# A change to a kernel

A Trainium2 kernel in raw Bass. Each change is traced through the code before it is run; then its result is given, and at the end why.

## The inputs

From the reference program:

~~~python
D_MODEL = 1024
BATCH = 1
SEQ = 1024
DEPTH = 1
DEC_BATCH = 8
DEC_SEQ = 1
PAST_LEN = 8192
PAGE_SIZE = 128
MIX_W = D_MODEL // 2
CHUNK = 128
A_GROUPS = 4
CONV_B = 3
POOL_WINDOWS = (2, 4, 8, 16)
POOL_CTX = 15
CONV_D = 31
N_BRANCH = 4
N_GROUPS_MOE = 4
EXPERTS_PER_GROUP = 8
N_EXPERTS = N_GROUPS_MOE * EXPERTS_PER_GROUP
TOP_K = 2
D_EXPERT = D_MODEL // 4
MOE_BLOCK = 128
EPS = 1e-6
D_IN = 2 * MIX_W + 3 * MIX_W + MIX_W + 2 * MIX_W + N_BRANCH * D_MODEL
SPLITS = (MIX_W, 2 * MIX_W, 3 * MIX_W, 4 * MIX_W, 5 * MIX_W, 6 * MIX_W, 7 * MIX_W, 8 * MIX_W)
kernel_name = 'hybrid_gmlp_conv_pool_conformer_hmoe_step'
~~~

The reference program's inputs, by name, type and shape:

~~~text
x_prompt: float32 [1, 1024, 1024]
x_sample: float32 [8, 1, 1024]
state_conv_b: float32 [1, 8, 2, 512]
state_pool: float32 [1, 8, 15, 512]
state_conv_d: float32 [1, 8, 30, 512]
c_prompt: float32 [1, 1024]
c_sample: float32 [8, 1024]
w_mod: float32 [1, 1024, 6144]
b_mod: float32 [1, 6144]
norm1_g: float32 [1, 1024]
norm2_g: float32 [1, 1024]
w_in: float32 [1, 1024, 8192]
a_ln_g: float32 [1, 512]
a_ln_b: float32 [1, 512]
a_ws: float32 [1, 4, 128, 128]
a_bs: float32 [1, 4, 128]
conv_b_w: float32 [1, 3, 512]
pool_w: float32 [1, 4, 128, 128]
pool_scale: float32 [1, 512]
conv_d_w: float32 [1, 31, 512]
conv_d_b: float32 [1, 512]
d_ln_g: float32 [1, 512]
d_ln_b: float32 [1, 512]
w_branch: float32 [1, 4, 512, 1024]
w_out: float32 [1, 1024, 1024]
w_rg: float32 [1, 1024, 4]
b_rg: float32 [1, 4]
w_re: float32 [1, 1024, 32]
b_re: float32 [1, 32]
w_eg: float32 [1, 32, 1024, 256]
w_eu: float32 [1, 32, 1024, 256]
w_ed: float32 [1, 32, 256, 1024]
final_g: float32 [1024]
~~~

## The kernel

This version passes the check below. Parts that the changes do not touch are left out, as marked.

~~~python
from contextlib import ExitStack
import numpy as np
import concourse.bass as bass
from concourse import mybir
F32 = mybir.dt.float32
F32R = mybir.dt.float32r
I32 = mybir.dt.int32
U32 = mybir.dt.uint32
ALU = mybir.AluOpType
ACT = mybir.ActivationFunctionType
AXX = mybir.AxisListType.X
P = 128
D = 1024
KD = D // P
LP = 1024
NS = 8
T = LP + NS
NT = 3
TT = T // NT
W = 512
KW = W // P
NV = 1 + NS
CD = 31
PC = 15
EPS = 1e-6
SLAB = 2 * D
TILES = LP // P + 1
NE = 32
NG = 4
FE = 256
BLOCKS = 50
MIN_BLOCKS = 18
NPAIR = 24
GUW = KD * 2 * FE
WB = 4
YB = 6
EW = GUW + 2 * D
GLW = CD - 1 + T
SW = T + 32
MIX_PAIRS = {"D": 4, "A": 2, "B": 6, "C": 2}
N_GROUPS = 2 * (sum(MIX_PAIRS.values()) + 4 * KD)
# ... lines 42 to 45 left out
def columns():
    at, where = 0, {}
    for name, n in (("ident", P), ("ones", P), ("cT", KD * 32),
                    ("cbw", 3 * KW), ("cdw", KW * CD), ("cdb", KW), ("dlg", KW), ("dlb", KW), ("pscale", KW),
                    ("ws00", KW), ("bs00", KW), ("st_b", KW * NS * 2), ("poolw", KW * P), ("inv", KW * PC),
                    ("modT", 16 * NV), ("psums", KW * NS), ("dsums", KW * NS), ("stats", 16),
                    ("tail_b", KW * 10), ("tail_p", KW * 23), ("smp", 2 * NS)):
        where[name] = (at, at + n)
        at += n
    return where, at
COLS, SMALL = columns()
LOADED = COLS["modT"][0]
def early_columns():
    at, where = 0, {}
    for name, n in (("wv", KD * W), ("st_d", KW * NS * (CD - 1)), ("st_p", KW * NS * PC), ("alg", W),
                    ("alb", W), ("aws", KW * P), ("abs", KW * P), ("vs", W)):
        where[name] = (at, at + n)
        at += n
    return where, at
ECOLS, _ = early_columns()
EARLY_LOADED = ECOLS["vs"][0]
def routing_columns():
    at, where = 0, {}
    for name, n in (("tri", P), ("iota", NE), ("thr", TILES), ("blocks", BLOCKS), ("after", BLOCKS), ("places", P),
                    ("pair", NPAIR), ("sign", NPAIR),
                    ("tokens", TILES), ("br", NG + NE), ("wr", KD * (NG + NE))):
        where[name] = (at, at + n)
        at += n
    return where, at
R3, R3W = routing_columns()
BE = 150
class Steps:
    def __init__(self, eng, sem):
        self.eng, self.sem, self.n = eng, sem, 0
    def link(self, ins):
        ins.then_inc(self.sem, 1)
        self.n = self.n + 1
        self.eng.wait_ge(self.sem, self.n)
    def loop(self, i, first, per):
        self.base, self.first, self.per = self.n, first, per
        self.n = (i - first) * per + self.base
    def done(self, turns):
        self.n = self.base + turns * self.per
def evacuated(q):
    n = (6 if q % 2 == 0 else 4) + q // 2
    if q >= Q0["C"]:
        n += min(2, (q - Q0["C"]) // 2)
        if q % 2:
            n += min(2, (q - Q0["C"] + 1) // 2)
    return n
def build(nc, A, O):
    ctx = ExitStack()
    with ctx:
        def sem(name):
            return ctx.enter_context(nc.semaphore(name))
        def tensor(name, shape, dtype=F32, where=ctx):
            return where.enter_context(nc.sbuf_tensor(name, shape, dtype))
        sm = tensor("sm", [P, SMALL])
        wts = tensor("wts", [P, 2, TILES])
# ... lines 105 to 108 left out
            we = tensor("we", [P, WB, EW], F32, c3)
            xg = tensor("xg", [P, 2, D], F32, c3)
            xgT = tensor("xgT", [P, 2, KD, P], F32, c3)
# ... lines 112 to 114 left out
            hmT = tensor("hmT", [P, 2, P], F32, c3)
            yb = tensor("yb", [P, 2, D], F32, c3)
            g2r = tensor("g2r", [P, 2, D], F32, c3)
            fg = tensor("fg", [P, D], F32, c3)
            x1 = tensor("x1", [P, YB, D], F32, c3)
            cs = tensor("cs", [P, 8], F32, c3)
        def area(name, width, *holders):
            out = []
            for tensors in holders:
                with ExitStack() as held:
                    out += [tensor(*t, held) for t in tensors]
            tensor(name, [P, width])
            return out
# ... lines 128 to 142 left out
        S = tensor("S", [P, 3 * SW])
        zeros = tensor("zeros", [P, 512])
        m, m_lo = area("area_m", KD * T, [("m", [P, KD * T], F32)], [("m_lo", [P, KD, T], F32R)])
        ps = ctx.enter_context(nc.psum_tensor("ps", [P, 8, 512], F32))
        def c(name):
            a, b = COLS[name]
            return sm[:, a:b]
        def e(name):
            a, b = ECOLS[name]
            return m[:, a:b]
# ... lines 153 to 158 left out
        ident, ones = c("ident"), c("ones")
# ... lines 160 to 192 left out
        def sbf(n, off=0, width=T):
            return S[:, n * SW + off:n * SW + off + width]
        def ln_row(n):
            return G[:, (n % KW) * T:(n % KW + 1) * T]
        def three(ap):
            return ap.rearrange("p (a t) -> p a t", a=NT)
        def pset(s):
            return ps[:, 3 * s:3 * s + 3, 0:TT]
# ... lines 201 to 281 left out
        xg_in = [sem("xg_in0"), sem("xg_in1")]
        we_in = [sem("we_in%d" % j) for j in range(WB)]
        wd_in = [sem("wd_in%d" % j) for j in range(WB)]
        turned = sem("turned")
        xgT_done = sem("xgT_done")
        gu_prod = sem("gu_prod")
        silu_done = sem("silu_done")
        hm_done = sem("hm_done")
        hm_turned = sem("hm_turned")
        hmT_done = sem("hmT_done")
        y_prod = sem("y_prod")
        y_copied = sem("y_copied")
        y_out = [sem("y_out0"), sem("y_out1")]
        gathers = sem("gathers")
        fg_in, g2_in = sem("fg_in"), sem("g2_in")
        y12_in = [sem("y12_in%d" % j) for j in range(TILES)]
        x1_in = [sem("x1_in%d" % j) for j in range(YB)]
        y1_scaled = sem("y1_scaled")
        c_sq_in, c_sq = sem("c_sq_in"), sem("c_sq")
        c_var, c_rstd = sem("c_var"), sem("c_rstd")
        c_normed, c_done = sem("c_normed"), sem("c_done")
        out_st = [sem("out_st%d" % j) for j in range(YB)]
        y12 = we[:, :, :].rearrange("p a n -> p (a n)").rearrange("p (t c n) -> p t c n", c=2, n=D)
        modd = nc.dram_tensor("mod_scratch", (2, P, 512), F32).ap()
        x1d = nc.dram_tensor("x1_scratch", (T, D), F32).ap()
        h2d = nc.dram_tensor("h2_scratch", (T, D), F32).ap()
        yd = nc.dram_tensor("y_scratch", (BLOCKS * P, D), F32).ap()
        def tile_rows(t):
            return (t * P, P) if t < TILES - 1 else (LP, NS)
        def r(name):
            a, b = R3[name]
            return r3[:, a:b]
        def send(sp, t):
            at, n = tile_rows(t)
            sp.wait_ge(c_done, t + 1)
            sp.dma_start(O["y"][at:at + n, :], x1[0:n, t % YB, :]).then_inc(out_st[t % YB], 16)
        def load_x1(sp, t):
            at, n = tile_rows(t)
            sp.dma_start(x1[0:n, t % YB, :], x1d[at:at + n, :]).then_inc(x1_in[t % YB], 16)
        def load_rows(sp, dst, dst_s, vec, done):
            by_vector = modd.rearrange("s (j v) n -> s v j n", v=32)
            halves = slice(2 * (vec % 2), 2 * (vec % 2) + 2)
            two_ = lambda ap: ap.rearrange("p (a n) -> p a n", a=2)
            if dst is not None:
                sp.dma_start(two_(dst), by_vector[vec // 2, 0, halves, :].partition_broadcast(P)).then_inc(done, 16)
            if dst_s is not None:
                sp.dma_start(two_(dst_s), by_vector[vec // 2, 1:NV, halves, :]).then_inc(done, 16)
        def pooled_in(ch):
            return 2 if ch % 2 == 0 else 1
        block = ctx.enter_context(nc.Block())
        @block.sync
        def _(sp):
            sp.dma_start(sm[:, 0:LOADED], A["small"]).then_inc(small_in, 16)
            def load_slab(j):
                sp.dma_start(slab[j], A["w_mod"][j]).then_inc(slab_in[j if j < 8 else j % 4], 16)
# ... lines 337 to 391 left out
            def load_wo(k):
                if k >= 3:
                    for a in range(2):
                        sp.wait_ge(wo_lo_done[a], (k - 1 - a) // 2)
                sp.dma_start(wo_raw[k % 3], A["w_out"][:, k, :]).then_inc(wo_in[k % 3], 16)
            def load_x(t):
                at, n = tile_rows(t)
                sp.dma_start(xt[0:n, t % 2, :], A["x_tok"][at:at + n, :]).then_inc(xt_in[t % 2], 16)
# ... lines 400 to 418 left out
            for t in range(TILES):
                at, n = tile_rows(t)
                sp.wait_ge(x1_done, t + 1)
                sp.dma_start(x1d[at:at + n, :], xt[0:n, t % 2, :]).then_inc(x1_out[t % 2], 16)
                sp.wait_ge(h2_done, t + 1)
                sp.dma_start(h2d[at:at + n, :], h2[0:n, t % 2, :]).then_inc(h2_out[t % 2], 16)
# ... lines 425 to 435 left out
            def load_experts(b, place, wait):
                ex = sp.value_load(block_e[0:1, bass.ds(b, 1)], min_val=0, max_val=NE - 1)
                if wait:
                    sp.wait_ge(gu_prod, b - 3)
                sp.dma_start(we[:, place, 0:GUW], A["w_exp"][bass.ds(ex, 1), :, 0:GUW].rearrange("o p n -> (o p) n")
                             ).then_inc(we_in[place], 16)
                if wait:
                    sp.wait_ge(y_prod, b - 3)
                sp.dma_start(we[:, place, GUW:], A["w_exp"][bass.ds(ex, 1), :, GUW:].rearrange("o p n -> (o p) n")
                             ).then_inc(wd_in[place], 16)
            for b in range(WB):
                if b == 2:
                    sp.wait_ge(gathers, 2)
                    sp.wait_ge(blocks_done, 2)
                load_experts(b, b, False)
            rest = sp.value_load(block_e[0:1, BLOCKS:BLOCKS + 1], min_val=0, max_val=NPAIR - 1)
            with sp.Fori(0, NPAIR // 2 - 1) as j:
                for pair in range(2):
                    with sp.If(2 * j + pair + 2 < rest + 1):
                        for s in range(2):
                            load_experts(4 * j + 4 + 2 * pair + s, 2 * pair + s, True)
            sp.wait_ge(y_zero, 16 * 2 * (BLOCKS - MIN_BLOCKS))
            load_rows(sp, g2r[:, 0, :], g2r[0:NS, 1, :], 3, g2_in)
            sp.dma_start(fg[:, :], A["final_g"]).then_inc(fg_in, 16)
            for t in range(YB):
                load_x1(sp, t)
            for t in range(TILES):
                send(sp, t)
                if t >= 1 and t + YB - 1 < TILES:
                    sp.wait_ge(out_st[t - 1], 16)
                    load_x1(sp, t + YB - 1)
            for j in range(YB):
                sp.wait_ge(out_st[j], 16 * (2 if j + YB < TILES else 1))
            sp.wait_ge(stored, 16 * 7)
        @block.tensor
        def _(pe):
            pe.wait_ge(small_in, 16)
            def mod_slab(j):
                pe.wait_ge(slab_in[j if j < 8 else j % 4], 16 if j < 8 else 16 * (j // 4))
                k = j % KD
                for q in range(4):
                    mmi = pe.matmul(ps[32 * q:32 * q + 32, 7 if j // KD == 2 else 6, :], cT[:, k, :],
                                    slab[j][:, q * 512:(q + 1) * 512], start=(k == 0), stop=(k == KD - 1))
                mmi.then_inc(slab_used, 1)
            for j in range(8):
                mod_slab(j)
                if j == 2:
                    pe.wait_ge(sq_added, KD - 1)
                    for t in range(TILES):
                        at, n = tile_rows(t)
                        mmi = pe.matmul(ps[0:n, 0, t:t + 1], sbf(2, at, n), ones[:, 0:1], start=True, stop=True)
                    mmi.then_inc(sq_prod, 1)
# ... lines 488 to 515 left out
            def group(q, s, before, rh, rl, nk):
                pe.wait_ge(hi_done, q + 1)
                pe.wait_ge(lo_done, q + 1)
                pe.wait_ge(evac[s], before)
                for k in range(nk):
                    for x, (w, rr) in enumerate(((w_hi, rh), (w_hi, rl), (w_lo, rh))):
                        for a in range(NT):
                            mmi = pe.matmul(ps[:, 3 * s + a, 0:TT], w[:, s, k, :], rr[:, k, a, :],
                                            start=(k == 0 and x == 0), stop=(k == nk - 1 and x == 2))
                mmi.then_inc(grp, 1)
            def pairs_of(name, first=0):
                q0 = Q0[name]
                gates = name[0] == "g"
                with pe.Fori(first, MIX_PAIRS.get(name, KD)) as i:
                    group(q0 + 2 * i, 0, evacuated(q0) + i, h3h, h3l, KD)
                    if gates:
                        pe.wait_ge(y_done, KW * (1 + "ABCD".index(name[1])))
                        group(q0 + 2 * i + 1, 1, evacuated(q0 + 1) + i, yh3, yl3, KW)
                    else:
                        group(q0 + 2 * i + 1, 1, evacuated(q0 + 1) + i, h3h, h3l, KD)
# ... lines 536 to 553 left out
            def pool_mix(ch):
                s = ch % 2
                pe.wait_ge(pooled, ch + 1)
                for a in range(NT):
                    mmi = pe.matmul(ps[:, 3 * s + a, 0:TT], poolw[:, ch, :],
                                    sbf(pooled_in(ch), PC + a * TT, TT), start=True, stop=True)
                mmi.then_inc(pool_prod, 1)
            def ln_sums(which):
                pe.wait_ge(evac[1], evacuated(Q0["C"] + 1 + 2 * which) - 1)
                for ch in range(KW):
                    if which == 1:
                        pe.wait_ge(ln_sq, ch + 1)
                    elif ch == 0:
                        pe.wait_ge(ln_in, 1)
                    for a in range(NT):
                        rhs = dc[:, ch, a * TT:(a + 1) * TT] if which == 0 else ln_row(ch + 1)[:, a * TT:(a + 1) * TT]
                        mmi = pe.matmul(ps[:, 3 + a, 0:TT], ones, rhs, start=(ch == 0), stop=(ch == KW - 1))
                    mmi.then_inc(ln_prod, 1)
# ... lines 572 to 604 left out
            def turn_h2(t):
                at, n = tile_rows(t)
                pe.wait_ge(h2_done, t + 1)
                if t:
                    pe.wait_ge(h2T_done, t)
                for k in range(KD):
                    mmi = pe.transpose(ps[:, 4 + k // 4, (k % 4) * P:(k % 4) * P + n],
                                       h2[0:n, t % 2, k * P:(k + 1) * P], ident[0:n, 0:n])
                mmi.then_inc(h2_turned, 1)
            def logits(t):
                at, n = tile_rows(t)
                pe.wait_ge(h2T_done, t + 1)
                if t:
                    pe.wait_ge(logit_read, t)
                else:
                    pe.wait_ge(r3_in, 16)
                for k in range(KD):
                    mmi = pe.matmul(ps[0:n, 6, 0:36], h2T[:, k, 0:n], r("wr").rearrange("p (k n) -> p k n", k=KD)[:, k, :],
                                    start=(k == 0), stop=(k == KD - 1))
                mmi.then_inc(logit_prod, 1)
            MS = MK[:, 2, :].rearrange("p (t e) -> p t e", t=TILES)
            def ranks(t):
                pe.wait_ge(mask_done, min(t + 1, TILES))
                for u in range(min(t + 1, TILES)):
                    mmi = pe.matmul(ps[:, 7, t * NE:(t + 1) * NE], r("tri") if u == t else ones, MS[:, u, :],
                                    start=(u == 0), stop=(u == min(t, TILES - 1)))
                return mmi
# ... lines 632 to 654 left out
            def turn(i, s, first=False):
                b = 2 * i + s
                pe.wait_ge(xg_in[s], 16 * (i + 1))
                if not first:
                    pe.wait_ge(xgT_done, b)
                for k in range(KD):
                    mmi = pe.transpose(ps[:, k // 4, (k % 4) * P:(k % 4 + 1) * P], xg[:, s, k * P:(k + 1) * P], ident)
                mmi.then_inc(turned, 1)
            def turn_hidden(b):
                pe.wait_ge(hm_done, b + 1)
                for f in range(2):
                    mmi = pe.transpose(ps[:, 4, f * P:(f + 1) * P], hm[:, f * P:(f + 1) * P], ident)
                mmi.then_inc(hm_turned, 1)
            def gate_up(b, s, place, loads):
                pe.wait_ge(we_in[place], 16 * loads)
                pe.wait_ge(xgT_done, b + 1)
                wv = we[:, place, 0:KD * 2 * FE].rearrange("p (k n) -> p k n", k=KD)
                for k in range(KD):
                    mmi = pe.matmul(ps[:, 2 + s, :], xgT[:, s, k, :], wv[:, k, :], start=(k == 0), stop=(k == KD - 1))
                mmi.then_inc(gu_prod, 1)
            def down(b, place, loaded, first=False):
                pe.wait_ge(wd_in[place], loaded)
                pe.wait_ge(hmT_done, b + 1)
                if not first:
                    pe.wait_ge(y_copied, b)
                wv = we[:, place, KD * 2 * FE:].rearrange("p (f n) -> p f n", f=2)
                for a in range(2):
                    for f in range(2):
                        mmi = pe.matmul(ps[:, 5 + a, :], hmT[:, f, :], wv[:, f, a * 512:(a + 1) * 512],
                                        start=(f == 0), stop=(f == 1))
                mmi.then_inc(y_prod, 1)
# ... lines 686 to 692 left out
            with pe.Fori(0, NPAIR // 2) as j:
                for p in range(2):
                    i = 2 * j + 1 + p
                    with pe.If(i < rest + 1):
                        for s in range(2):
                            b, place = 4 * j + 2 + 2 * p + s, (2 + 2 * p + s) % WB
                            turn(i + s, 1 - s)
                            turn_hidden(b - 1)
                            gate_up(b, s, place, j + 1 + p)
                            down(b - 1, (place - 1) % WB, 16 * j + 16 + 16 * (p if s else 0))
            turn_hidden(2 * rest + 1)
            with pe.If(odd > 0):
                down(2 * rest + 1, 1, 8 * rest + 16)
            with pe.If(odd < 1):
                down(2 * rest + 1, 3, 8 * rest + 8)
        @block.scalar
        def _(act):
            act.wait_ge(x_in, 16)
            act.wait_ge(small_in, 16)
            for k in range(KD):
                if k >= 2:
                    act.wait_ge(sq_added, max(1, k - 2))
                act.activation(sbf(k % 2), xT[:, k, :], ACT.Square).then_inc(sq_ready, 1)
            act.wait_ge(rstd_in, 1)
            act.activation(st[:, 0:TILES], st[:, 0:TILES], ACT.Sqrt).then_inc(rstd_ready, 1)
            act.wait_ge(wv_in, 16)
            for a in range(2):
                half = slice(a * KD * W // 2, (a + 1) * KD * W // 2)
                act.activation(y_hi[:, half], e("wv")[:, half], ACT.Copy).then_inc(wv_hi, 1)
            act.wait_ge(h_f32, 1)
            act.activation(h_hi[:, :, LP:T], h_f[:, :, LP:T], ACT.Copy).then_inc(h_hi_done, 1)
            for k in range(KD):
                act.activation(h_hi[:, k, 0:LP], xT[:, k, 0:LP], ACT.Identity, bias=modT[:, k, 0:1],
                               scale=modT[:, 8 + k, 0:1]).then_inc(h_hi_done, 1)
            def split_hi(pr, s, wait=True):
                act.wait_ge(raw_in, 16 * (pr + 1))
                if wait:
                    act.wait_ge(grp, 2 * pr + s - 1)
                act.activation(w_hi[:, s, :, :].rearrange("p k n -> p (k n)"), raw[:, s, :], ACT.Copy
                               ).then_inc(hi_done, 1)
            for t in range(TILES):
# ... lines 734 to 740 left out
                act.activation(sbf(s, 0, W)[0:n], ps[0:n, 3 * s, :], ACT.Gelu_apprx_tanh,
                               accum_out=st[0:n, 4 * s:4 * s + 1]).then_inc(evac[s], 1)
                act.wait_ge(v_dve, 2 * t + 1)
                act.activation(sbf(2, 0, W)[0:n], sbf(s, 0, W)[0:n], ACT.Square,
                               accum_out=st[0:n, 4 * s + 1:4 * s + 2]).then_inc(v_act, 1)
                act.wait_ge(v_dve, 2 * t + 2)
                act.activation(st[0:n, 4 * s + 2:4 * s + 3], st[0:n, 4 * s + 2:4 * s + 3], ACT.Sqrt).then_inc(v_act, 1)
# ... lines 748 to 766 left out
            def merged_hi(j):
                act.wait_ge(m_ready, j + 1)
                act.activation(m_hi[:, bass.ds(j, 1), :].rearrange("p o t -> p (o t)"),
                               mm[:, bass.ds(j, 1), :].rearrange("p o t -> p (o t)"), ACT.Copy).then_inc(m_hi_done, 1)
            def gates(name, between=None):
                q0 = Q0[name]
                def pair(i, more=True):
                    act.wait_ge(grp, q0 + 2 * i + 1)
                    act.wait_ge(evac[1], evacuated(q0 + 1) + i)
                    act.activation(three(sbf(0)), pset(0), ACT.Sigmoid).then_inc(evac[0], 1)
                    if more:
                        split_hi(q0 // 2 + i + 1, 0)
                        act.wait_ge(grp, q0 + 2 * i + 2)
                        split_hi(q0 // 2 + i + 1, 1)
# ... lines 781 to 795 left out
            for j in range(3 * KW):
                q, s = Q0["B"] + j, j % 2
                act.wait_ge(grp, q + 1)
                if j % 3 == 0:
                    act.wait_ge(evac[(q - 2) % 2] if j else evac[1], evacuated(q - 2) + 1 if j else evacuated(q - 1) + 1)
                    act.activation(three(sbf(0)), pset(s), ACT.Copy).then_inc(evac[s], 1)
                split_hi(q // 2 + 1, s)
            gates("gB")
            for ch in range(KW):
# ... lines 805 to 808 left out
                else:
                    act.wait_ge(gap_zero, 1)
                act.activation(three(sbf(0, PC)), pset(s), ACT.Copy).then_inc(evac[s], 1)
                split_hi(q // 2 + 1, s)
                if ch == 1:
                    for j in range(KW):
                        act.wait_ge(ln_mean, j + 1)
                        act.activation(ln_row(j + 1), dc[:, j, :], ACT.Square).then_inc(ln_sq, 1)
            act.wait_ge(ln_rstd, 1)
            act.activation(ln_row(1), ln_row(1), ACT.Sqrt).then_inc(ln_rstd, 1)
            def silus():
                for ch in range(KW):
                    act.wait_ge(ln_norm, ch + 1)
                    act.activation(dc[:, ch, :], dc[:, ch, :], ACT.Silu, bias=c("dlb")[:, ch:ch + 1],
                                   scale=c("dlg")[:, ch:ch + 1]).then_inc(ln_y, 1)
            gates("gC", silus)
            act.wait_ge(ln_y, KW)
            act.wait_ge(grp, Q0["gD"])
            for ch in range(KW):
                act.activation(yh[:, ch, :], dc[:, ch, :], ACT.Copy).then_inc(ln_y, 1)
            gates("gD")
            act.wait_ge(grp, N_GROUPS - 1)
            for k in range(KD):
                if k == 2:
                    merged_hi(KD - 1)
                act.wait_ge(wo_in[k % 3], 16 * (k // 3 + 1))
                act.activation(wo_hi[:, k, :], wo_raw[k % 3], ACT.Copy).then_inc(wo_hi_done, 1)
            def normalise(t):
                n, s = tile_rows(t)[1], t % 2
                act.wait_ge(x1_done, t + 1)
                act.activation(sq[0:n, :], xt[0:n, s, :], ACT.Square, accum_out=rt[0:n, 140:141]).then_inc(x1_sq, 1)
                act.wait_ge(x1_var, t + 1)
                act.activation(rt[0:n, 141:142], rt[0:n, 141:142], ACT.Sqrt).then_inc(x1_rstd, 1)
            def h2_columns(t):
                n = tile_rows(t)[1]
                act.wait_ge(h2_turned, t + 1)
                if t:
                    act.wait_ge(logit_prod, t)
                act.activation(h2T[:, :, 0:n].rearrange("p (a k) n -> p a k n", a=2),
                               ps[:, 4:6, :].rearrange("p a (k n) -> p a k n", k=4)[:, :, :, 0:n], ACT.Copy
                               ).then_inc(h2T_done, 1)
            def exponentials(t):
                n = tile_rows(t)[1]
                act.wait_ge(gexp_in, t + 1)
                act.activation(rt[0:n, 60:64], rt[0:n, 0:4], ACT.Exp, bias=rt[0:n, 142:143],
                               accum_out=rt[0:n, 143:144]).then_inc(gexp_done, 1)
                act.wait_ge(eexp_in, t + 1)
                act.activation(rt[0:n, 145:146], rt[0:n, 144:145], ACT.Exp).then_inc(eexp_done, 1)
# ... lines 857 to 867 left out
            def columns_out(b, s, used=True):
                act.wait_ge(turned, b + 1)
                if used:
                    act.wait_ge(gu_prod, b - 1)
                act.activation(xgT[:, s, :, :].rearrange("p (a k) n -> p a (k n)", a=2), ps[:, 0:2, :], ACT.Copy
                               ).then_inc(xgT_done, 1)
            def silu(b, s, used=True):
                act.wait_ge(gu_prod, b + 1)
                if used:
                    act.wait_ge(hm_done, b)
                act.activation(sg[:, :], ps[:, 2 + s, 0:FE], ACT.Silu).then_inc(silu_done, 1)
            def store(b, s):
                act.wait_ge(y_copied, b + 1)
                act.dma_start(yd[bass.ds(b * P, P), :], yb[:, s, :]).then_inc(y_out[s], 16)
            columns_out(0, 0, False)
            columns_out(1, 1, False)
            silu(0, 0, False)
            columns_out(2, 0)
            silu(1, 1)
            store(0, 0)
            with act.Fori(1, NPAIR) as i:
                with act.If(i < rest + 1):
                    for s in range(2):
                        columns_out(2 * i + s + 1, 1 - s)
                        silu(2 * i + s, s)
                        store(2 * i + s - 1, 1 - s)
            store(2 * rest + 1, 1)
            act.wait_ge(y_out[0], 16 * rest + 16)
            act.wait_ge(y_out[1], 16 * rest + 16)
            def scale_y1(t):
                n = tile_rows(t)[1]
                act.wait_ge(y12_in[t], 32)
                act.activation(y12[0:n, t, 0, :], y12[0:n, t, 0, :], ACT.Copy, scale=wts[0:n, 0, t:t + 1]
                               ).then_inc(y1_scaled, 1)
            scale_y1(0)
            for t in range(TILES + 1):
                if t + 1 < TILES:
                    scale_y1(t + 1)
                if t < TILES:
                    n, j = tile_rows(t)[1], t % YB
                    act.wait_ge(c_sq_in, t + 1)
                    act.activation(y12[0:n, t, 0, :], x1[0:n, j, :], ACT.Square, accum_out=cs[0:n, 2 * (t % 2):2 * (t % 2) + 1]
                                   ).then_inc(c_sq, 1)
                if t:
                    n, v = tile_rows(t - 1)[1], 2 * ((t - 1) % 2) + 1
                    act.wait_ge(c_var, t)
                    act.activation(cs[0:n, v:v + 1], cs[0:n, v:v + 1], ACT.Sqrt).then_inc(c_rstd, 1)
                    act.wait_ge(c_rstd, t)
                    x = x1[0:n, (t - 1) % YB, :]
                    act.activation(x, x, ACT.Copy, scale=cs[0:n, v:v + 1]).then_inc(c_normed, 1)
        @block.gpsimd
        def _(pool):
            pool.memset(zeros[:, :], 0.0).then_inc(zeros_ready, 1)
            for a in range(2):
                half = slice(a * KD * W // 2, (a + 1) * KD * W // 2)
                pool.wait_ge(wv_hi, a + 1)
                pool.tensor_tensor(y_lo[:, half], e("wv")[:, half], y_hi[:, half].bitcast(F32), ALU.subtract
                                   ).then_inc(wv_lo, 1)
            for k in range(1, KD, 2):
                pool.wait_ge(h_f32, k + 2)
                pool.wait_ge(h_hi_done, k + 2)
                pool.tensor_tensor(h_lo[:, k, :], h_f[:, k, :], h_hi[:, k, :].bitcast(F32), ALU.subtract
                                   ).then_inc(h_lo_done[1], 1)
            pool.wait_ge(early_in, 16)
            pool.affine_select(out=aws, in_=aws, compare_op=ALU.is_ge, fill=0.0, base=0,
                               pattern=[[0, KW], [1, P]], channel_multiplier=-1).then_inc(masked, 1)
            def split_lo(pr, s, wait=True):
                pool.wait_ge(raw_in, 16 * (pr + 1))
                pool.wait_ge(hi_done, 2 * pr + s + 1)
                if wait:
                    pool.wait_ge(grp, 2 * pr + s - 1)
                pool.tensor_tensor(w_lo[:, s, :, :].rearrange("p k n -> p (k n)"), raw[:, s, :],
                                   w_hi[:, s, :, :].rearrange("p k n -> p (k n)").bitcast(F32), ALU.subtract
                                   ).then_inc(lo_done, 1)
# ... lines 942 to 954 left out
            def gather(i, s, used=True):
                b = 2 * i + s
                if used:
                    pool.wait_ge(turned, b - 1)
                pool.tensor_copy(idx[:, s:s + 1], table[:, bass.ds(b, 1)]).then_inc(idx_done, 1)
                pool.wait_ge(idx_done, b + 1)
                pool.sem_inc(gathers, 1)
                pool.indirect_dma_start(
                    xg[:, s, :], None, h2d, bass.IndirectOffsetOnAxis(ap=idx[:, s:s + 1].bitcast(U32), axis=0)
                ).then_inc(xg_in[s], 16)
            gather(0, 0, False)
            gather(0, 1, False)
            gather(1, 0)
            pool.wait_ge(blocks_done, 2)
            rest = pool.value_load(block_e[0:1, BLOCKS:BLOCKS + 1], min_val=0, max_val=NPAIR - 1)
            with pool.Fori(1, NPAIR) as i:
                with pool.If(i < rest + 1):
                    gather(i, 1)
                    gather(i + 1, 0)
            pool.wait_ge(y_out[0], 16 * rest + 16)
            pool.wait_ge(y_out[1], 16 * rest + 16)
            pool.sem_inc(gathers, 1)
            for t in range(TILES):
                n = tile_rows(t)[1]
                for ch in range(2):
                    j = ch * TILES + t
                    pool.indirect_dma_start(
                        y12[0:n, t, ch, :], None, yd,
                        bass.IndirectOffsetOnAxis(ap=slots[0:n, j:j + 1].bitcast(U32), axis=0)
                    ).then_inc(y12_in[t], 16)
            pool.wait_ge(fg_in, 16)
            for t in range(TILES):
                n, x = tile_rows(t)[1], x1[0:tile_rows(t)[1], t % YB, :]
                pool.wait_ge(c_normed, t + 1)
                pool.tensor_tensor(x, x, fg[0:n, :], ALU.mult).then_inc(c_done, 1)
        @block.vector
        def _(dve):
            steps = Steps(dve, dve_step)
            link = steps.link
            SUB, ADD, MUL = ALU.subtract, ALU.add, ALU.mult
            tt, ts, stt, cp = dve.tensor_tensor, dve.tensor_scalar, dve.scalar_tensor_tensor, dve.tensor_copy
            for k in range(1, KD):
                dve.wait_ge(sq_ready, k + 1)
                if k > 1:
                    dve.wait_ge(sq_added, k - 1)
                tt(sbf(2), sbf(0 if k == 1 else 2), sbf(k % 2), ADD).then_inc(sq_added, 1)
            dve.wait_ge(sq_prod, 1)
            link(dve.memset(st[:, 0:TILES], 1.0))
            link(ts(st[:, 0:TILES - 1], ps[:, 0, 0:TILES - 1], 1.0 / D, EPS, MUL, ADD))
            ts(st[0:NS, TILES - 1:TILES], ps[0:NS, 0, TILES - 1:TILES], 1.0 / D, EPS, MUL, ADD).then_inc(evac[0], 1)
            dve.wait_ge(evac[0], 1)
            dve.reciprocal(st[:, 0:TILES], st[:, 0:TILES]).then_inc(rstd_in, 1)
            dve.wait_ge(rstd_row, 1)
            tt(xT[:, :, LP:T], xT[:, :, LP:T], ps[:, 5, 0:NS].unsqueeze(1).to_broadcast([P, KD, NS]), MUL).then_inc(scaled, 1)
            for k in range(KD):
                tt(xT[:, k, 0:LP].rearrange("p (a n) -> p a n", a=2), xT[:, k, 0:LP].rearrange("p (a n) -> p a n", a=2),
                   ps[:, 3:5, :], MUL).then_inc(scaled, 1)
            def modulation(s, scale):
                R, at = mod_rows[s], slice(scale, scale + 64)
                link(tt(R, ps[:, 7 if s == 2 else 6, :], mod_const[:, s, :], ADD))
                if scale >= 0:
                    link(stt(R[at], R[at], 1.0, mod_const[at, 3, :], ADD, MUL))
                dve.engine_nop().then_inc(mod_ready, 1)
# ... lines 1018 to 1028 left out
            for k in range(KD):
                hk = h_f[:, k, :]
                ts(hk[:, 0:LP], xT[:, k, 0:LP], modT[:, 8 + k, 0:1], modT[:, k, 0:1], MUL, ADD).then_inc(h_f32, 1)
                if k % 2:
                    dve.wait_ge(h_f32, k + 1)
# ... lines 1034 to 1037 left out
            for t in range(TILES):
# ... lines 1039 to 1041 left out
                link(ts(w[:, 3:4], w[:, 0:1], -1.0 / W, None, MUL))
                ts(v, v, w[:, 3:4], None, ADD).then_inc(v_dve, 1)
                dve.wait_ge(v_act, 2 * t + 1)
                link(ts(w[:, 2:3], w[:, 1:2], 1.0 / W, EPS, MUL, ADD))
# ... lines 1046 to 1067 left out
            def split_y(ch, src):
                link(cp(yh[:, ch, :], src))
                tt(yl[:, ch, :], src, yh[:, ch, :].bitcast(F32), SUB).then_inc(y_done, 1)
# ... lines 1071 to 1085 left out
            def tap(ch, l):
                link(stt(dc[:, ch, 0:LP], gl[:, ch, bass.ds(l, LP)], cdw[:, ch, bass.ds(l, 1)], dc[:, ch, 0:LP],
                         MUL, ADD))
            def first_tap(ch):
                link(ts(dc[:, ch, 0:LP], gl[:, ch, 0:LP], cdw[:, ch, 0:1], c("cdb")[:, ch:ch + 1], MUL, ADD))
                link(stt(dc[:, ch, LP:T], gl[:, ch, GLW - NS:GLW], cdw[:, ch, CD - 1:CD], dsums[:, ch, :], MUL, ADD))
                link(ts(dc[:, ch, LP:T], dc[:, ch, LP:T], c("cdb")[:, ch:ch + 1], None, ADD))
# ... lines 1093 to 1107 left out
            def merged_lo(j):
                dve.wait_ge(m_hi_done, j + 1)
                one = lambda ap: ap[:, bass.ds(j, 1), :].rearrange("p o t -> p (o t)")
                tt(one(m_lo), one(mm), one(m_hi).bitcast(F32), SUB).then_inc(m_lo_done, 1)
            def gates(name, chunks=(), between=None):
                for ch in chunks:
                    first_tap(ch)
# ... lines 1115 to 1166 left out
            dve.wait_ge(ln_prod, KW)
            ts(three(ln_row(0)), pset(1), 1.0 / W, None, MUL).then_inc(evac[1], 1)
            X = PC + LP
            for ch in range(KW):
# ... lines 1171 to 1186 left out
                link(cp(tail_p[:, ch, :], x0[:, LP:LP + PC + NS]))
                stt(p[:, X:X + NS], p[:, X:X + NS], 1.0 / width, x0[:, X:X + NS], MUL, SUB).then_inc(pooled, 1)
                if ch == 0:
                    dve.wait_ge(evac[1], evacuated(Q0["C"] + 1))
# ... lines 1191 to 1193 left out
                o = sbf(3 - pooled_in(ch))
                ts(three(o), pset(s), c("pscale")[:, ch:ch + 1], None, MUL).then_inc(evac[s], 1)
                dve.wait_ge(evac[s], evacuated(q + 2) - (1 if ch == 1 else 0))
                split_y(ch, o)
                if ch == 1:
                    dve.wait_ge(ln_prod, 2 * KW)
                    ts(three(ln_row(1)), pset(1), 1.0 / W, EPS, MUL, ADD).then_inc(evac[1], 1)
                    dve.wait_ge(evac[1], evacuated(q + 2))
                    dve.reciprocal(ln_row(1), ln_row(1)).then_inc(ln_rstd, 1)
            dve.wait_ge(y_done, 3 * KW)
            dve.engine_nop().then_inc(tails_p, 1)
            def normalise():
                dve.wait_ge(ln_mean, KW)
                dve.wait_ge(ln_rstd, 2)
                for ch in range(KW):
                    tt(dc[:, ch, :], dc[:, ch, :], ln_row(1), MUL).then_inc(ln_norm, 1)
# ... lines 1210 to 1224 left out
            def residual(t):
                n, s = tile_rows(t)[1], t % 2
                R = rows if t < TILES - 1 else rows_s
# ... lines 1228 to 1231 left out
                if t >= 2:
                    dve.wait_ge(h2_out[s], 16 * (t // 2))
                    dve.wait_ge(h2_turned, t - 1)
                tt(two(h2[0:n, s, :]), ps[0:n, 2 * s:2 * s + 2, :], two(R[0:n, 0, :]), MUL).then_inc(o_read, 1)
                dve.wait_ge(o_read, t + 1)
                dve.wait_ge(xt_in[s], 16 * (t // 2 + 1))
# ... lines 1238 to 1245 left out
            def route(t):
# ... lines 1247 to 1255 left out
                link(cp(z[:, 56:57], zi[:, 0:1]))
                ts(z[:, 142:143], z[:, 48:49], -1.0, None, MUL).then_inc(gexp_in, 1)
                link(ts(z[:, 116:120], r("iota")[0:n, 0:NG], z[:, 56:57], None, ALU.is_equal))
                link(tt(z[:, 64:96].rearrange("p (g e) -> p g e", g=NG), z[:, 4:36].rearrange("p (g e) -> p g e", g=NG),
# ... lines 1260 to 1287 left out
            link(dve.tensor_reduce(expert, cmp_[:, 0:NE], AXX, ADD))
            ts(expert, expert, float(NE - 1), None, ALU.min).then_inc(expert_in, 1)
            link(tt(base, end, nb, SUB))
            rank = cmp_[:, 0:TILES * NE].rearrange("p (t e) -> p t e", t=TILES)
# ... lines 1292 to 1318 left out
            link(cp(block_e[:, BLOCKS + 1:BLOCKS + 2], rt[:, BE + 2:BE + 3]))
            ts(slots[:, :], slot, float(P), None, MUL).then_inc(blocks_done, 1)
            dve.wait_ge(table_done, 1)
            dve.wait_ge(blocks_done, 2)
            rest = dve.value_load(block_e[0:1, BLOCKS:BLOCKS + 1], min_val=0, max_val=NPAIR - 1)
            def hidden(b, s):
                dve.wait_ge(silu_done, b + 1)
                tt(hm[:, :], ps[:, 2 + s, FE:2 * FE], sg[:, :], MUL).then_inc(hm_done, 1)
            def hidden_columns(b):
                dve.wait_ge(hm_turned, b + 1)
                cp(hmT[:, :, :].rearrange("p f n -> p (f n)"), ps[:, 4, 0:2 * P]).then_inc(hmT_done, 1)
            def copy_y(b, i, s, used=True):
                dve.wait_ge(y_prod, b + 1)
                if used:
                    dve.wait_ge(y_out[s], 16 * i)
                cp(two(yb[:, s, :]), ps[:, 5:7, :]).then_inc(y_copied, 1)
            hidden(0, 0)
            hidden_columns(0)
# ... lines 1337 to 1339 left out
            hidden(2, 0)
            copy_y(1, 0, 1, False)
            hidden_columns(2)
            hidden(3, 1)
            copy_y(2, 1, 0)
            with dve.Fori(2, NPAIR) as i:
                with dve.If(i < rest + 1):
                    hidden_columns(2 * i - 1)
                    hidden(2 * i, 0)
                    copy_y(2 * i - 1, i - 1, 1)
                    hidden_columns(2 * i)
                    hidden(2 * i + 1, 1)
                    copy_y(2 * i, i, 0)
            hidden_columns(2 * rest + 1)
            copy_y(2 * rest + 1, rest, 1)
            dve.wait_ge(g2_in, 32)
            def combine(t):
                n, j = tile_rows(t)[1], t % YB
                a, b_, x = y12[0:n, t, 0, :], y12[0:n, t, 1, :], x1[0:n, j, :]
                dve.wait_ge(y1_scaled, t + 1)
                dve.wait_ge(y12_in[t], 32)
                link(stt(b_, b_, wts[0:n, 1, t:t + 1], a, MUL, ADD))
                link(tt(b_, b_, g2r[0:n, 0 if t < TILES - 1 else 1, :], MUL))
                dve.wait_ge(x1_in[j], 16 * (t // YB + 1))
                tt(x, x, b_, ADD).then_inc(c_sq_in, 1)
            def last_norm(t):
                n = tile_rows(t)[1]
                total, rstd = (cs[0:n, 2 * (t % 2) + a:2 * (t % 2) + a + 1] for a in range(2))
                dve.wait_ge(c_sq_in, t + 1)
                dve.wait_ge(c_sq, t + 1)
                link(ts(rstd, total, 1.0 / D, EPS, MUL, ADD))
                dve.reciprocal(rstd, rstd).then_inc(c_var, 1)
            for t in range(TILES + 1):
                if t < TILES:
                    combine(t)
                if t:
                    last_norm(t - 1)
def kernel(**inputs):
    import concourse.bacc as bacc
    from concourse.bass_utils import run_bass_kernel_spmd
    a = {k: np.asarray(v) for k, v in inputs.items()}
    f = np.float32
    def chan(x, n):
        x = np.moveaxis(x, -1, 0)
        return np.moveaxis(x.reshape((n, P) + x.shape[1:]), 0, 1)
    def kmaj(w):
        return w.reshape(-1, P, w.shape[1]).transpose(1, 0, 2)
    def rep(x):
        return np.broadcast_to(x.reshape(1, -1), (P, x.size))
    def fill(where, width, parts):
        out = np.zeros((P, width), f)
        for name, x in parts.items():
            lo, hi = where[name]
            out[:, lo:hi] = np.asarray(x).reshape(P, hi - lo)
        return out
    x = np.concatenate([a["x_prompt"][0], a["x_sample"][:, 0]], axis=0)
    cc = np.concatenate([a["c_prompt"], a["c_sample"]], axis=0)
# ... lines 1397 to 1406 left out
        ident=eye, ones=np.ones((P, P), f), cT=cT, cbw=np.moveaxis(chan(a["conv_b_w"][0], KW), 2, 1), cdw=chan(a["conv_d_w"][0], KW),
# ... lines 1408 to 1414 left out
    def cols(first, n=P):
        return w_in[:, :, first:first + n].reshape(P, -1)
    u, gb, gc, xin, pin, ga, gg = (x_ * W for x_ in (0, 2, 3, 4, 5, 6, 7))
    order = []
    for ch in range(KW):
        order += [gg + ch * P, ga + ch * P]
    order += [u + ch * P for ch in range(KW)]
    for ch in range(KW):
# ... lines 1423 to 1454 left out
    A = {k: nc.dram_tensor(k, v.shape, mybir.dt.from_np(v.dtype), kind="ExternalInput").ap() for k, v in arrays.items()}
    O = {k: nc.dram_tensor("out_" + k, v, F32, kind="ExternalOutput").ap() for k, v in shapes.items()}
# ... lines 1457 to 1459 left out
    def rows_of(tail):
        return tail.transpose(2, 1, 0).reshape(tail.shape[2], W)
    tb, tp, td = (rows_of(o[k]) for k in ("tail_b", "tail_p", "tail_d"))
    def state(keep, tail):
        return np.concatenate([keep, tail[-NS:, None, :]], axis=1)[None]
# ... lines 1465 to 1467 left out
~~~

## The check

Each version is built for the chip and then run in the instruction-level simulator with its race detector on. The run must end, and the outputs must be finite and agree with the reference within bounds. A version can fail by a data race, a semaphore race, a deadlock, NaN or inf, wrong values, a read of memory that it has not written, or a refusal by the build. The simulator fills memory that was never written with NaN and refuses most reads of bytes that still belong to an earlier tile.

## Change 1, to the kernel above

~~~diff
--- before.py
+++ after.py
@@ -296,10 +296,10 @@
         fg_in, g2_in = sem("fg_in"), sem("g2_in")
         y12_in = [sem("y12_in%d" % j) for j in range(TILES)]
         x1_in = [sem("x1_in%d" % j) for j in range(YB)]
-        y1_scaled = sem("y1_scaled")
+        y_mixed = sem("y_mixed")
         c_sq_in, c_sq = sem("c_sq_in"), sem("c_sq")
         c_var, c_rstd = sem("c_var"), sem("c_rstd")
-        c_normed, c_done = sem("c_normed"), sem("c_done")
+        diag_done, c_done = sem("diag_done"), sem("c_done")
         out_st = [sem("out_st%d" % j) for j in range(YB)]
         y12 = we[:, :, :].rearrange("p a n -> p (a n)").rearrange("p (t c n) -> p t c n", c=2, n=D)
         modd = nc.dram_tensor("mod_scratch", (2, P, 512), F32).ap()
@@ -311,13 +311,19 @@
         def r(name):
             a, b = R3[name]
             return r3[:, a:b]
+        def x1_tile(t):
+            n = tile_rows(t)[1]
+            return x1[0:n, t, :] if t < YB else we[0:n, WB - 1, (t - YB) * D:(t - YB + 1) * D]
+        def diag(choice, t):
+            j = choice * TILES + t
+            return xgT[:, j // KD, j % KD, :] if j < 2 * KD else hmT[:, j - 2 * KD, :]
         def send(sp, t):
             at, n = tile_rows(t)
             sp.wait_ge(c_done, t + 1)
-            sp.dma_start(O["y"][at:at + n, :], x1[0:n, t % YB, :]).then_inc(out_st[t % YB], 16)
+            sp.dma_start(O["y"][at:at + n, :], x1_tile(t)).then_inc(out_st[t % YB], 16)
         def load_x1(sp, t):
             at, n = tile_rows(t)
-            sp.dma_start(x1[0:n, t % YB, :], x1d[at:at + n, :]).then_inc(x1_in[t % YB], 16)
+            sp.dma_start(x1_tile(t), x1d[at:at + n, :]).then_inc(x1_in[t % YB], 16)
         def load_rows(sp, dst, dst_s, vec, done):
             by_vector = modd.rearrange("s (j v) n -> s v j n", v=32)
             halves = slice(2 * (vec % 2), 2 * (vec % 2) + 2)
@@ -459,11 +465,12 @@
             sp.dma_start(fg[:, :], A["final_g"]).then_inc(fg_in, 16)
             for t in range(YB):
                 load_x1(sp, t)
+            sp.wait_ge(y_out[0], 16 * rest + 16)
+            sp.wait_ge(y_out[1], 16 * rest + 16)
+            for t in range(YB, TILES):
+                load_x1(sp, t)
             for t in range(TILES):
                 send(sp, t)
-                if t >= 1 and t + YB - 1 < TILES:
-                    sp.wait_ge(out_st[t - 1], 16)
-                    load_x1(sp, t + YB - 1)
             for j in range(YB):
                 sp.wait_ge(out_st[j], 16 * (2 if j + YB < TILES else 1))
             sp.wait_ge(stored, 16 * 7)
@@ -705,6 +712,19 @@
                 down(2 * rest + 1, 1, 8 * rest + 16)
             with pe.If(odd < 1):
                 down(2 * rest + 1, 3, 8 * rest + 8)
+            def mix(t):
+                n = tile_rows(t)[1]
+                pe.wait_ge(y12_in[t], 32)
+                if t >= 4:
+                    pe.wait_ge(c_sq_in, t - 3)
+                for a in range(2):
+                    for ch in range(2):
+                        mmi = pe.matmul(ps[0:n, 2 * (t % 4) + a, :], diag(ch, t)[0:n, 0:n],
+                                        y12[0:n, t, ch, a * 512:(a + 1) * 512], start=(ch == 0), stop=(ch == 1))
+                mmi.then_inc(y_mixed, 1)
+            pe.wait_ge(diag_done, 1)
+            for t in range(TILES):
+                mix(t)
         @block.scalar
         def _(act):
             act.wait_ge(x_in, 16)
@@ -894,27 +914,15 @@
             store(2 * rest + 1, 1)
             act.wait_ge(y_out[0], 16 * rest + 16)
             act.wait_ge(y_out[1], 16 * rest + 16)
-            def scale_y1(t):
-                n = tile_rows(t)[1]
-                act.wait_ge(y12_in[t], 32)
-                act.activation(y12[0:n, t, 0, :], y12[0:n, t, 0, :], ACT.Copy, scale=wts[0:n, 0, t:t + 1]
-                               ).then_inc(y1_scaled, 1)
-            scale_y1(0)
             for t in range(TILES + 1):
-                if t + 1 < TILES:
-                    scale_y1(t + 1)
                 if t < TILES:
-                    n, j = tile_rows(t)[1], t % YB
+                    n, at = tile_rows(t)[1], 2 * (t % 4)
                     act.wait_ge(c_sq_in, t + 1)
-                    act.activation(y12[0:n, t, 0, :], x1[0:n, j, :], ACT.Square, accum_out=cs[0:n, 2 * (t % 2):2 * (t % 2) + 1]
-                                   ).then_inc(c_sq, 1)
+                    act.activation(y12[0:n, t, 0, :], x1_tile(t), ACT.Square, accum_out=cs[0:n, at:at + 1]).then_inc(c_sq, 1)
                 if t:
-                    n, v = tile_rows(t - 1)[1], 2 * ((t - 1) % 2) + 1
+                    n, v = tile_rows(t - 1)[1], 2 * ((t - 1) % 4) + 1
                     act.wait_ge(c_var, t)
                     act.activation(cs[0:n, v:v + 1], cs[0:n, v:v + 1], ACT.Sqrt).then_inc(c_rstd, 1)
-                    act.wait_ge(c_rstd, t)
-                    x = x1[0:n, (t - 1) % YB, :]
-                    act.activation(x, x, ACT.Copy, scale=cs[0:n, v:v + 1]).then_inc(c_normed, 1)
         @block.gpsimd
         def _(pool):
             pool.memset(zeros[:, :], 0.0).then_inc(zeros_ready, 1)
@@ -982,11 +990,6 @@
                         y12[0:n, t, ch, :], None, yd,
                         bass.IndirectOffsetOnAxis(ap=slots[0:n, j:j + 1].bitcast(U32), axis=0)
                     ).then_inc(y12_in[t], 16)
-            pool.wait_ge(fg_in, 16)
-            for t in range(TILES):
-                n, x = tile_rows(t)[1], x1[0:tile_rows(t)[1], t % YB, :]
-                pool.wait_ge(c_normed, t + 1)
-                pool.tensor_tensor(x, x, fg[0:n, :], ALU.mult).then_inc(c_done, 1)
         @block.vector
         def _(dve):
             steps = Steps(dve, dve_step)
@@ -1352,28 +1355,38 @@
                     copy_y(2 * i, i, 0)
             hidden_columns(2 * rest + 1)
             copy_y(2 * rest + 1, rest, 1)
+            for ch in range(2):
+                for t in range(TILES):
+                    n = tile_rows(t)[1]
+                    last = ts(diag(ch, t)[0:n, 0:n], ident[0:n, 0:n], wts[0:n, ch, t:t + 1], None, MUL)
+            last.then_inc(diag_done, 1)
             dve.wait_ge(g2_in, 32)
+            dve.wait_ge(fg_in, 16)
             def combine(t):
-                n, j = tile_rows(t)[1], t % YB
-                a, b_, x = y12[0:n, t, 0, :], y12[0:n, t, 1, :], x1[0:n, j, :]
-                dve.wait_ge(y1_scaled, t + 1)
-                dve.wait_ge(y12_in[t], 32)
-                link(stt(b_, b_, wts[0:n, 1, t:t + 1], a, MUL, ADD))
-                link(tt(b_, b_, g2r[0:n, 0 if t < TILES - 1 else 1, :], MUL))
-                dve.wait_ge(x1_in[j], 16 * (t // YB + 1))
-                tt(x, x, b_, ADD).then_inc(c_sq_in, 1)
+                n = tile_rows(t)[1]
+                y, x = y12[0:n, t, 1, :], x1_tile(t)
+                dve.wait_ge(y_mixed, t + 1)
+                link(tt(two(y), ps[0:n, 2 * (t % 4):2 * (t % 4) + 2, :], two(g2r[0:n, 0 if t < TILES - 1 else 1, :]), MUL))
+                dve.wait_ge(x1_in[t % YB], 16 * (t // YB + 1))
+                tt(x, x, y, ADD).then_inc(c_sq_in, 1)
             def last_norm(t):
-                n = tile_rows(t)[1]
-                total, rstd = (cs[0:n, 2 * (t % 2) + a:2 * (t % 2) + a + 1] for a in range(2))
-                dve.wait_ge(c_sq_in, t + 1)
+                n, at = tile_rows(t)[1], 2 * (t % 4)
+                total, rstd = (cs[0:n, at + a:at + a + 1] for a in range(2))
                 dve.wait_ge(c_sq, t + 1)
                 link(ts(rstd, total, 1.0 / D, EPS, MUL, ADD))
                 dve.reciprocal(rstd, rstd).then_inc(c_var, 1)
-            for t in range(TILES + 1):
+            def finish(t):
+                n, at = tile_rows(t)[1], 2 * (t % 4)
+                x = x1_tile(t)
+                dve.wait_ge(c_rstd, t + 1)
+                stt(x, x, cs[0:n, at + 1:at + 2], fg[0:n, :], MUL, MUL).then_inc(c_done, 1)
+            for t in range(TILES + 2):
                 if t < TILES:
                     combine(t)
-                if t:
+                if 1 <= t <= TILES:
                     last_norm(t - 1)
+                if t >= 2:
+                    finish(t - 2)
 def kernel(**inputs):
     import concourse.bacc as bacc
     from concourse.bass_utils import run_bass_kernel_spmd
~~~

### Trace

1. Hunks, in order.
 - Semaphores: `y1_scaled` becomes `y_mixed`, and `c_normed` becomes `diag_done`.
 - New helpers: `x1_tile(t)` gives `x1` slots 0..5 for t<6 and `we` place 3 for t=6..8. `diag(choice, t)` gives 18 [P,P] blocks in `xgT` (16) and `hmT` (2). `send` and `load_x1` use `x1_tile`, with semaphores still indexed t % YB.
 - SP: six loads, two waits on `y_out`, three more loads, then nine sends. The `out_st[t - 1]` wait before a reload is gone.
 - PE: `mix(t)` writes banks 2*(t%4) and the next one, waits on `y12_in`, `c_sq_in` and `diag_done`, and increments `y_mixed`.
 - ACT: `scale_y1` and the final scaling are gone. `cs` is indexed by t % 4.
 - Pool: the final multiply by `fg` is gone.
 - DVE: builds the diagonals, `combine` reads PSUM, `last_norm` drops one wait, and `finish` is new and increments `c_done`.

2. Does the new x1 area overlap y12? EW = 4096 + 2048 = 6144 and `we` holds 24576 elements. y12 tiles 0..8 take 9*2048 = 18432 elements, ending exactly where place 3 starts (3*6144 = 18432). x1 tiles 6, 7, 8 take 18432..21503. They are disjoint, and within the 6144 of place 3.

3. Is place 3 still in use when load 6 is issued? SP waits `y_out[0]` and `y_out[1]` at 16*rest+16. Stores of slot 0 are blocks 0,2,..,2*rest, and of slot 1 blocks 1,..,2*rest+1, so rest+1 each. The last `store(2 * rest + 1, 1)` waits `y_copied`, which follows `y_prod` of the last `down`. Expert loads are limited to pair 2j+pair+2 <= rest, so each is consumed by a PE wait. Place 3 is free and the threshold is the final count. Closed.

4. Diagonals in `xgT` and `hmT`: who touched them last? PE reads both up to the last `down`, and DVE has passed `wait_ge(y_prod, b + 1)` for b = 2*rest+1 inside the final `copy_y`. The loop also turns one extra block: with i=rest and s=1, ACT runs `columns_out(2*rest+2, 0)`, writing xgT slot 0. That stands before `silu(2*rest+1, 1)` on ACT, whose queue the Trainium skill (PSUM page) calls strict FIFO. DVE passed that silu's `silu_done` in `hidden(2*rest+1, 1)`. So the write precedes the diagonals. j runs 0..17: 0..15 in `xgT`, 16 and 17 in `hmT`. For t=8, n=8, an 8 by 8 corner is both written and read. Every element used has been written.

5. PE reads the diagonals after `diag_done` >= 1, attached to the last of 18 `ts` on one engine. `wts` rows are used as before, with `[0:n, ch, t:t+1]` a per-partition scalar. All operands are fp32 and in SBUF at partition 0. Matmul: lhsT [n,n], rhs [n,512], output [n,512], one bank. The sum is w0*y0 + w1*y1, with start on ch 0 and stop on ch 1, so each bank's group is complete before the next begins. Legal and correct.

6. Banks: mix(0) uses 0,1; mix(1) 2,3; mix(2) 4,5; mix(3) 6,7; mix(4) 0,1 again. The old readers are ACT in 0,1 (before silu, step 4) and 2,3 (silu), and DVE in 2..7 (before the diagonals). mix(4) waits `c_sq_in` >= 1, after combine(0) has read banks 0,1; mix(8) waits 5, after combine(4). No overlapping bank access.

7. combine(t) waits `y_mixed` t+1, then overwrites y12[t,1] after PE has read it. ACT's Square overwrites y12[t,0] after `c_sq_in` t+1, again after the mix. The second DVE instruction reads y behind a `link`. Fine. `g2r` is covered by 32 on `g2_in`, `fg` by 16 on `fg_in`.

8. `cs` reuse: Square(4) writes cs column 0 after combine(4), which on DVE follows last_norm(2) and finish(1). last_norm(0) and finish(0) are earlier too, and finish(0) waited for ACT's Sqrt. finish(t) needs `c_rstd` t+1; ACT issues Sqrt(t) in its turn t+1 after Square(t+1), which needs only combine(t+1), done in DVE trip t+1. DVE trip t+2 runs combine(t+2), last_norm(t+1), finish(t). No cycle: mix(t+2) needs at most combine(t-2). The last trip, 10, runs finish(8) only, with Sqrt(8) issued at ACT trip 9. Its x is ordered after Square by `c_sq`.

9. Loads of x1: does each semaphore carry one transfer at a time? SP issues loads 0..5 on `x1_in[0..5]`, +16 each. After the `y_out` waits it issues load 6 on `x1_in[0]`, load 7 on `x1_in[1]` and load 8 on `x1_in[2]`. The consumer of tile 0 is `dve.wait_ge(x1_in[t % YB], 16 * (t // YB + 1))`, i.e. `x1_in[0]` >= 16; for tile 6 it is 32.
 Before the change, load 6 followed `sp.wait_ge(out_st[0], 16)`, which follows c_done 1, hence combine(0)'s wait. That chain is removed. Do the `y_out` waits replace it? They concern ACT stores of `yb`; nothing in them waits on `x1_in[0]`, and DVE's combine(0) comes after the diagonals and `mix(0)`, later than the last store's data is copied. So loads 0 and 6 have no ordering by completion, and the increments of load 6 are not ordered with the wait for 16.

10. Could queue order on SP save it? The Trainium skill (DMA page) states that completion is not FIFO per issuing engine, and that two DMAs in flight sharing one semaphore can let a wait pass through the later one's early engine completions. Load 8 has 8 partitions, so fewer engines carry its data and the sequencer writes the remaining increments at once. `x1_in[2]` can thus gain 8 immediately while load 2 might be outstanding. In time load 0 probably lands long before, so values would be right, but no wait on any path makes it so. The finding stands for j = 0, 1, 2.

11. Remaining: `out_st[0]` receives sends 0 and 6, possibly together, but its only wait is now the final 32, met by both in full. Sends wait `c_done` t+1, incremented by DVE in order. x1 slots are no longer reused, so no data hazard arises from that. Tile 6..8 waits at 32 cover both loads completely.

12. Weighing: arithmetic, banks, overlays and waits between engines close. The one open fault is structural and present on every run: the wait for 16 on `x1_in[0..2]` can be met by increments of either of two unordered loads. The forecast is that the race detector reports a semaphore race. The doubt is whether it treats two loads on one queue as ordered.

Verdict before the run: it fails with a semaphore race (chance of passing: 17 in 100).

### Result

The version failed with a semaphore race.

~~~text
SemaphoreRace: DVE (I-6378) waits for semaphore $235 x1_in0 >= 16, which can be met by SP (I-647) (incremented it to 16) and also by SP (I-659) (incremented it to 32): on hardware the wait may pass after either.
~~~

## Trying a fix

Step 9: DVE I-6378 is `combine(0)`'s wait on `x1_in0` for 16; SP I-647 is load 0 and I-659 load 6. Loads 7 and 8 repeat it on `x1_in[1]` and `x1_in[2]`. SP must see each first load complete before issuing the second; this needs no further semaphore.

~~~diff
--- before.py
+++ after.py
@@ -469,4 +469,5 @@
             sp.wait_ge(y_out[1], 16 * rest + 16)
             for t in range(YB, TILES):
+                sp.wait_ge(x1_in[t - YB], 16)
                 load_x1(sp, t)
             for t in range(TILES):
~~~

Loads 6, 7 and 8 now start only after the full 16 of loads 0, 1 and 2, so their increments follow those that the waits for 16 count. SP's new waits depend only on loads already issued, so they add no cycle. The `out_st` pairs are waited for only at their totals. The remaining risk is a fault hidden so far, such as the diagonals written over `xgT`, whose order against the extra `columns_out` rests on ACT's queue. Chance of passing: 87 in 100.

The patched version passed the check.

The run confirms that the check passes with the three waits; the patched version was not run on a chip. The patch cures the fault for all three shared semaphores and keeps the change. It gives up overlap of loads 6, 7 and 8 with loads 0, 1 and 2 in turn. The shared `out_st` needs no mending.

## Why change 1 failed

An increment outside a wait's count is safe when it is ordered after that wait or after the increments that the wait counted. Before the change, SP's waits on `c_done`, in the sends ahead of each reload, gave the first. The Trainium skill's DMA page denies that one issuing engine's DMAs complete in order, so SP's queue gives neither. On a chip combine(0) could read stale data, although no chip run shows it.

The trace in hindsight. Step 9 decided it by following the counts of loads 0 and 6 to a removed chain that had no replacement; step 10 added the rule on DMA completion. The recount agrees: 9*2048 = 18432 = 3*6144, mix(8) waits for 5, the last DVE trip is 10, and load 8 with 8 partitions gives an early 16 - 8 = 8. The result settles step 12's doubt: the detector does not treat two loads on SP's queue as ordered. The shared `out_st` semaphores of step 11 remain in the patched version, where each has a single wait for its full total.

To carry over. When a change drops the wait in front of a DMA whose semaphore an earlier DMA also increments, look for a wait that counts only the earlier one. If there is one, check that the later DMA is still ordered after that wait, for instance through a consumer's semaphore, or after the earlier DMA's full count. A semaphore that is awaited only at its full total, as `out_st` is here, needs no such order.
